# A change to a kernel

A Trainium2 kernel in raw Bass for eight cores. Each change is traced through the code before it is run; then its result is given, and at the end why.

## The inputs

From the reference program:

~~~python
D_MODEL = 1024
BATCH = 2
SEQ = 8192
DEPTH = 2
D_MIX = D_MODEL
D_GMLP = D_MIX // 2
D_CONV = D_MIX - D_GMLP
GMLP_HEADS = 4
GMLP_HEAD_DIM = D_GMLP // GMLP_HEADS
CHUNK = 128
CONV_WIDTH = 31
CONV_GROUPS = 4
D_IN = 2 * D_GMLP + 2 * D_CONV
N_EXPERTS = 16
N_EXPERT_GROUPS = 4
EXPERTS_PER_GROUP = N_EXPERTS // N_EXPERT_GROUPS
TOP_K = 2
D_EXPERT = D_MODEL // 2
DEEPNORM_ALPHA = (2.0 * DEPTH) ** 0.25
DEEPNORM_BETA = (8.0 * DEPTH) ** -0.25
LN_EPS = 1e-5
kernel_name = "hybrid_gmlp_conformer_grouped_moe_deepnorm"
def setup_inputs(seed: int = 0) -> dict:
    key = jax.random.key(seed)
    ks = jax.random.split(key, 24)
    f32 = jnp.float32
    def nrm(k, shape, scale):
        return jax.random.normal(k, shape, f32) * scale
    return {
        "x": jax.random.normal(ks[0], (BATCH, SEQ, D_MODEL), f32),
        "w_in": nrm(ks[1], (DEPTH, D_MODEL, D_IN), D_MODEL ** -0.5),
        "b_in": nrm(ks[2], (DEPTH, D_IN), 0.02),
        "v_ln_g": 1.0 + nrm(ks[3], (DEPTH, D_GMLP), 0.05),
        "v_ln_b": nrm(ks[4], (DEPTH, D_GMLP), 0.02),
        "w_spatial": nrm(ks[5], (DEPTH, GMLP_HEADS, CHUNK, CHUNK), CHUNK ** -0.5),
        "b_spatial": 1.0 + nrm(ks[6], (DEPTH, GMLP_HEADS, CHUNK), 0.1),
        "conv_w": nrm(ks[7], (DEPTH, CONV_WIDTH, D_CONV), CONV_WIDTH ** -0.5),
        "conv_b": nrm(ks[8], (DEPTH, D_CONV), 0.02),
        "gn_g": 1.0 + nrm(ks[9], (DEPTH, D_CONV), 0.05),
        "gn_b": nrm(ks[10], (DEPTH, D_CONV), 0.02),
        "w_out": nrm(ks[11], (DEPTH, D_MIX, D_MODEL), DEEPNORM_BETA * D_MIX ** -0.5),
        "b_out": nrm(ks[12], (DEPTH, D_MODEL), 0.02),
        "ln1_g": 1.0 + nrm(ks[13], (DEPTH, D_MODEL), 0.05),
        "ln1_b": nrm(ks[14], (DEPTH, D_MODEL), 0.02),
        "w_router": nrm(ks[15], (D_MODEL, N_EXPERTS), D_MODEL ** -0.5),
        "router_bias": nrm(ks[16], (N_EXPERTS,), 0.01),
        "w_gate": nrm(ks[17], (DEPTH, N_EXPERTS, D_MODEL, D_EXPERT), D_MODEL ** -0.5),
        "w_up": nrm(ks[18], (DEPTH, N_EXPERTS, D_MODEL, D_EXPERT), D_MODEL ** -0.5),
        "w_down": nrm(ks[19], (DEPTH, N_EXPERTS, D_EXPERT, D_MODEL), DEEPNORM_BETA * D_EXPERT ** -0.5),
        "ln2_g": 1.0 + nrm(ks[20], (DEPTH, D_MODEL), 0.05),
        "ln2_b": nrm(ks[21], (DEPTH, D_MODEL), 0.02),
    }
~~~

## The kernel

This version passes the check below. Parts that the changes do not touch are left out, as marked.

~~~python
import numpy as np
import concourse.bass as bass
import concourse.mybir as mybir
from concourse.bass_utils import run_bass_kernel_spmd
from contextlib import ExitStack
F32 = mybir.dt.float32
BF16 = mybir.dt.bfloat16
AF = mybir.ActivationFunctionType
ALU = mybir.AluOpType
AX = mybir.AxisListType
D = 1024
DEPTH = 2
NT = 17
TOK = NT * 128
NE = 16
ALPHA = (2.0 * DEPTH) ** 0.25
EPS = 1e-5
CW = 31
CAP = 384
NSLOT = NE * CAP
BIG = 65536.0
NCORES = 8
I32 = mybir.dt.int32
DT_SIZE = {F32: 4, BF16: 2, I32: 4}
CELL = 256
class Op:
    __slots__ = ("eng", "fn", "deps", "dma", "idx", "sig", "sigval", "sem", "semval", "noinst", "t1", "group")
class Sched:
    ENGS = ("pe", "act", "dve", "pool", "sp")
    NDMA = {"pool": 32, "sp": 24, "act": 8}
    def __init__(self, prefix=""):
        self.prefix = prefix
        self.ops = {e: [] for e in self.ENGS}
        self.cells = {}
        self.dma_n = {q: 0 for q in self.NDMA}
        self.free = {e: 0.0 for e in self.ENGS}
        self.dma_free = 0.0
        self.last = None
    @staticmethod
    def _is_chip(ap):
        return type(ap.tensor).__name__ in ("SBTensorHandle", "PSumTensorHandle")
    def _cells(self, ap):
# ... lines 43 to 80 left out
        return res
    def add(self, eng, fn, reads=(), writes=(), dma=False, extra_deps=(), dur=0.1, nbytes=0, group=None):
        op = Op()
        op.eng, op.fn, op.dma, op.sig = eng, fn, dma, False
# ... lines 85 to 157 left out
    def tails(self):
        out = []
        for eng in self.ENGS:
            real = [o for o in self.ops[eng] if o.fn is not None and not o.dma and not o.noinst]
            if real:
                out.append(real[-1])
            last = {}
            for o in self.ops[eng]:
                if o.dma:
                    last[o.sem] = o
            out.extend(last.values())
        return out
    def make_sems(self, nc, es):
        sems = {}
        for eng in self.ENGS:
            sems[("eng", eng)] = es.enter_context(nc.semaphore(self.prefix + "s_" + eng))
        for q, k in self.NDMA.items():
            for i in range(min(k, self.dma_n[q])):
                sems[("dma", q, i)] = es.enter_context(nc.semaphore("%sd_%s%d" % (self.prefix, q, i)))
        self.sems = sems
        return sems
    def number(self):
        for eng in self.ENGS:
            cnt = 0
            for op in self.ops[eng]:
                if op.sig and not op.dma:
                    cnt += 1
                    op.sigval = cnt
    def emit(self, nc, block):
        block.tensor(self.runner("pe"))
        block.scalar(self.runner("act"))
        block.vector(self.runner("dve"))
        block.gpsimd(self.runner("pool"))
        block.sync(self.runner("sp"))
    def wait_all(self, e, ops):
        for d in ops:
            if d.dma:
                e.wait_ge(self.sems[("dma",) + d.sem], d.semval)
            else:
                e.wait_ge(self.sems[("eng", d.eng)], d.sigval)
    def runner(self, eng):
            lst = self.ops[eng]
            sems = self.sems
            def body(e):
                waited = {}
                for op in lst:
                    for d in op.deps:
                        if d.dma:
                            key, val = ("dma",) + d.sem, d.semval
# ... lines 207 to 211 left out
                    if op.dma:
                        key = ("dma",) + op.sem
                        prev = op.semval - 16
                        if prev > 0 and waited.get(key, 0) < prev:
                            e.wait_ge(sems[key], prev)
                            waited[key] = prev
# ... lines 218 to 224 left out
                        ins.then_inc(sems[("dma",) + op.sem], 16)
# ... lines 226 to 229 left out
    def __init__(self, ap_f32, words):
        self.base = ap_f32
        self.words = words
        self.off = 0
    def reset(self, off=0):
        self.off = off
    def alloc(self, shape, dtype):
        n = 1
        for s in shape[1:]:
            n *= s
        nbytes = n * DT_SIZE[dtype]
        nbytes = (nbytes + CELL - 1) // CELL * CELL
        w = nbytes // 4
        assert self.off + w <= self.words, ("arena overflow", self.off, w, self.words)
        v = self.base[0:shape[0], self.off:self.off + w]
        self.off += w
        if dtype != F32:
            v = v.bitcast(dtype)
        v = v[:, 0:n]
        if len(shape) == 2:
            return v
        names = "abcdefg"[: len(shape) - 1]
        pat = "p (" + " ".join(names) + ") -> p " + " ".join(names)
        kw = {names[i]: shape[i + 1] for i in range(len(names) - 1)}
        return v.rearrange(pat, **kw)
class Run:
    def __init__(self, S):
        self.S = S
        self.ths = []
        self.now = 0.0
    def spawn(self, gen, t=None):
        self.ths.append([self.now if t is None else t, gen, None])
    def go(self):
        while self.ths:
            best = None
            for th in self.ths:
                if th[2] is not None:
                    r = th[2]()
                    if r is None:
                        continue
                    th[0] = max(th[0], r)
                    th[2] = None
                if best is None or th[0] < best[0]:
                    best = th
            assert best is not None, "no thread can go on"
            self.now = best[0]
            self.S.last = None
            try:
                y = next(best[1])
            except StopIteration:
                self.ths.remove(best)
                continue
            if y is None:
                if self.S.last is not None:
                    best[0] = max(best[0], self.S.last.t1)
            elif callable(y):
# ... lines 286 to 288 left out
class Ring:
    def __init__(self, items):
        self.items = [[0.0, x] for x in items]
    def poll(self):
        return min(t for (t, _) in self.items) if self.items else None
    def get(self):
        yield self.poll
        while not self.items:
            yield self.poll
        it = min(self.items, key=lambda q: q[0])
        self.items.remove(it)
        return it[1]
    def put(self, x, t):
        self.items.append([t, x])
NB = 256
NU = 16
NPRE = 11
STAGED = (0, 1, 2, 3, 6, 8, 10, 12)
UNIT = 8192
ORDER = tuple((q % 4) * 4 + q // 4 for q in range(16))
NJ = CAP // 128
NSEG = NSLOT // 128
def build_program():
    nc = bass.Bass("TRN2", target_bir_lowering=False, dynamic_dma_scratch_size=8192)
    x1b = [nc.dram_tensor("x1b", [TOK, D], BF16).ap()] * DEPTH
    gd = [nc.dram_tensor("gd%d" % l, [NSLOT, 2], F32).ap() for l in range(DEPTH)]
    wst = [[nc.dram_tensor("wst%d_%d" % (l, u), [128, 4096], BF16).ap() for u in range(3 * len(STAGED))] for l in range(DEPTH)]
    x1d = nc.dram_tensor("x1d", [TOK, D], F32).ap()
    dr = {}
    def din(name, shape):
        dr[name] = nc.dram_tensor(name, list(shape), F32, kind="ExternalInput").ap()
        return dr[name]
    x_d = din("x", (TOK, D))
# ... lines 322 to 343 left out
    out_d = nc.dram_tensor("out", [2048, D], F32, kind="ExternalOutput").ap()
    S = Sched()
    RUN = Run(S)
    AW = 181248 // 4
    blocks = [(0, 1)] + [(1 + 2 * b, 2) for b in range(8)]
    nblk = len(blocks)
    with ExitStack() as es:
        def sb(name, shape, dt):
            return es.enter_context(nc.sbuf_tensor(name, list(shape), dt))
        ident = sb("ident", (128, 128), F32)
        identb = sb("identb", (128, 128), BF16)
        cmat = sb("cmat", (128, 128), F32)
# ... lines 356 to 388 left out
        l2g_bc, l2b_bc = lnp[:, 2 * D:3 * D], lnp[:, 3 * D:4 * D]
        prm = [dict(pcol=sb("pcol", (128, 64), F32), cwc=sb("cwc", (128, 124), F32),
                    WmT=sb("WmT", (128, 4, 128), BF16), Ch=sb("Ch", (128, 4, 128), F32),
                    brow=sb("brow", (65, 1536), BF16))] * DEPTH
        arena_t = sb("arena", (128, AW), F32)
        ps = es.enter_context(nc.psum_tensor("ps", [128, 8, 512], F32))
        A = Arena(arena_t[:, :], AW)
        units = [A.alloc((128, 4096), BF16) for _ in range(NU)]
        moe0 = A.off
        def unit3(u, k):
            return units[u].rearrange("p (k f) -> p k f", k=k)
# ... lines 400 to 402 left out
        xTb = [A.alloc((128, 8, NB), BF16) for _ in range(2)]
        dk_flat = A.alloc((128, 4 * 4096), BF16)
        Dk = [dk_flat[:, cc * CW * 128:(cc + 1) * CW * 128].rearrange("p (k c) -> p k c", c=128) for cc in range(4)]
# ... lines 406 to 428 left out
        ybR = Ring([6, 7])
        def ncols(ap):
            n = 1
            for (_, c) in list(ap.ap)[1:]:
                n *= int(c)
            return n
        def mm(out, lhsT, rhs, start, stop, tp=None):
            d = max(0.06, ncols(rhs) * 0.00047 * (4 if rhs.dtype == F32 else 1))
            if tp is None:
                return S.add("pe", lambda e: e.matmul(out, lhsT, rhs, start=start, stop=stop),
                             reads=[lhsT, rhs], writes=[out], dur=d)
            return S.add("pe", lambda e: e.matmul(out, lhsT, rhs, start=start, stop=stop, tile_position=tp),
                         reads=[lhsT, rhs], writes=[out], dur=d)
        def tr(out, in_, idn):
            return S.add("pe", lambda e: e.transpose(out, in_, idn), reads=[in_, idn], writes=[out],
                         dur=0.24 if in_.dtype == F32 else 0.13)
        tset = [None]
        SETS = {AF.Gelu_apprx_tanh: "g", AF.Tanh: "g", AF.Sqrt: "q", AF.Exp: "e", AF.Silu: "s"}
        def act(out, in_, func, bias=None, scale=None):
            kw = {}
            if bias is not None:
                kw["bias"] = bias
            if scale is not None:
                kw["scale"] = scale
            d = 0.24 + ncols(out) / 1200.0
            st = SETS.get(func)
            if st is not None and st != tset[0]:
                tset[0] = st
                d += 1.3
            return S.add("act", lambda e: e.activation(out=out, in_=in_, func=func, **kw),
                         reads=[in_, bias, scale], writes=[out], dur=d)
        def vdur(eng, out, two):
            n = ncols(out)
            if eng == "pool":
                return 0.2 + n * (0.0021 if two else 0.0012)
            return 0.16 + n / 960.0
        def tsc(eng, out, in0, s1, s2, op0, op1=None):
            d = vdur(eng, out, False)
            if op1 is None:
                return S.add(eng, lambda e: e.tensor_scalar(out=out, in0=in0, scalar1=s1, scalar2=None, op0=op0),
                             reads=[in0, s1], writes=[out], dur=d)
            return S.add(eng, lambda e: e.tensor_scalar(out=out, in0=in0, scalar1=s1, scalar2=s2, op0=op0, op1=op1),
                         reads=[in0, s1, s2], writes=[out], dur=d)
        def stt(out, in0, scalar, in1, op0, op1):
            return S.add("dve", lambda e: e.scalar_tensor_tensor(out=out, in0=in0, scalar=scalar, in1=in1, op0=op0, op1=op1),
                         reads=[in0, scalar, in1], writes=[out], dur=vdur("dve", out, True))
        def tt(eng, out, in0, in1, op):
            return S.add(eng, lambda e: e.tensor_tensor(out=out, in0=in0, in1=in1, op=op),
                         reads=[in0, in1], writes=[out], dur=vdur(eng, out, True))
        def cp(eng, out, in_):
            if eng == "act":
                return act(out, in_, AF.Copy)
            return S.add(eng, lambda e: e.tensor_copy(out=out, in_=in_), reads=[in_], writes=[out],
                         dur=vdur(eng, out, False))
        def any_cp(out, in_):
            return cp("act" if S.free["act"] <= S.free["dve"] else "dve", out, in_)
        def red(out, in_, op):
            return S.add("dve", lambda e: e.tensor_reduce(out=out, in_=in_, axis=AX.X, op=op), reads=[in_], writes=[out],
                         dur=0.16 + ncols(in_) / 960.0)
        def recip(out, in_):
            return S.add("dve", lambda e: e.reciprocal(out=out, in_=in_), reads=[in_], writes=[out],
                         dur=0.1 + ncols(in_) / 150.0)
        def dma(q, out, in_, after=(), nbytes=0, group=None):
            return S.add(q, lambda e: e.dma_start(out=out, in_=in_), reads=[in_], writes=[out], dma=True,
                         extra_deps=after, dur=0.6 if q == "pool" else 0.3, nbytes=nbytes, group=group)
        def memset(eng, ap, val):
            return S.add(eng, lambda e: e.memset(ap, val), writes=[ap], dur=0.2)
        def bn_stats(out, in_):
            return S.add("dve", lambda e: e.bn_stats(out=out, in_=in_), reads=[in_], writes=[out],
                         dur=0.1 + ncols(in_) / 860.0)
        def bn_aggr(out, in_):
            return S.add("dve", lambda e: e.bn_aggr(out=out, in_=in_), reads=[in_], writes=[out], dur=0.2)
        def poolpow(out, in_, k):
            return S.add("pool", lambda e: e.tensor_tensor(out=out, in0=in_, in1=mhalf[:, 0:k], op=ALU.pow),
                         reads=[in_, mhalf[:, 0:k]], writes=[out], dur=0.55)
        memset("pool", ident[:, :], 1.0)
        def asel(out, pattern, base, cm):
            S.add("pool", lambda e: e.affine_select(out=out, in_=out, pattern=pattern, compare_op=ALU.is_ge,
                                                    fill=0.0, base=base, channel_multiplier=cm),
                  reads=[out], writes=[out], dur=0.4)
# ... lines 509 to 532 left out
        def set_bound(e):
            bound[0] = e.alloc_register("slot_bound")
            e.reg_mov(bound[0], NSLOT - 1)
            bound[1] = e.alloc_register("token_bound")
            e.reg_mov(bound[1], TOK - 1)
        S.add("pool", set_bound)
        S.ops["pool"][-1].noinst = True
        F = {}
        def T1():
            return S.last.t1 if S.last is not None else RUN.now
        def W(key):
            return lambda: F.get(key)
        def done(key):
            F[key] = T1()
        def params_thread(l):
            P = prm[l]
# ... lines 549 to 561 left out
            q = "act" if l == 0 else "sp"
            for (r0, src) in ((0, b_in_d), (16, cb_d), (20, gg_d), (24, gb_d), (28, vg_d)):
                n = 16 if r0 == 0 else 4
                dma(q, stA[r0:r0 + n, :], src[l].rearrange("(r p) -> r p", p=128), nbytes=8192, group=("stA", l))
            dma(q, stB[0:124, :], cw_d[l].rearrange("k (c p) -> (k c) p", p=128), nbytes=65536)
            dma(q, wsp[:, :, :], wsp_d[l].rearrange("h i j -> i h j"), nbytes=262144)
# ... lines 568 to 572 left out
            if l == 0:
                F["early"] = [o for o in S.ops["act"] if o.dma] + [o for o in S.ops["sp"] if o.dma]
            else:
                yield RUN.now + 40.0
# ... lines 577 to 579 left out
            yield
            cp("dve", pc[:, 0:32], ps[:, bk, 0:32])
            cp("dve", P["cwc"][:, :], ps[:, bk, 128:252])
            yield
            mm(ps[:, bk, 0:4], cmat[:, :], pc[:, 16:20], True, True)
            yield
            cp("dve", pc[:, 32:36], ps[:, bk, 0:4])
            tsc("dve", pc[:, 36:40], pc[:, 12:16], 0.5, None, ALU.mult)
            tsc("dve", pc[:, 40:48], pc[:, 20:28], 0.5, None, ALU.mult)
            done(("cwc", l))
            yield
            S.add("pool", lambda e, w=wsp: e.affine_select(out=w[:, :, :], in_=w[:, :, :], pattern=[[0, 4], [-1, 128]],
                                                           compare_op=ALU.is_ge, fill=0.0, base=0, channel_multiplier=1),
                  reads=[wsp[:, :, :]], writes=[wsp[:, :, :]], dur=1.0)
            yield
            pb = ps[:, bk, :].rearrange("p (a b) -> p a b", a=4)
            for h in range(4):
                tr(pb[:, h, :], wsp[:, h, :], ident[:, :])
            yield
            cp("dve", P["WmT"][:, :, :], pb)
            cp("dve", WmT32[:, :, :], pb)
            yield
            for h in range(4):
                mm(pb[:, h, :], bcb[:, h * 128:(h + 1) * 128], WmT32[:, h, :], True, False)
                mm(pb[:, h, :], ones_row[0:1, :], bs_row[0:1, h, :], False, True)
            yield
            cp("dve", P["Ch"][:, :, :], pb)
            banks.put(bk, T1())
            yield
            for half in range(2):
                for r in (0, 32, 64):
                    rf = rowf[:, half * 768:half * 768 + 768]
                    cp("dve", rt[:, :], rf)
                    cp("dve", P["brow"][r:r + 1, half * 768:(half + 1) * 768], rt[r:r + 1, :])
                    if r < 64:
                        tt("dve", rf, rf, rt[:, :], ALU.subtract)
                    yield
            done(("params", l))
            l1_load(l)
            if l > 0:
                l2_load(l - 1)
        def l2_load(l):
            dma("sp", l2g_bc, l2g_d[l].partition_broadcast(128), nbytes=524288)
            dma("sp", l2b_bc, l2b_d[l].partition_broadcast(128), nbytes=524288)
        def l1_load(l):
            dma("sp", l1g_bc, l1g_d[l].partition_broadcast(128), nbytes=524288)
            dma("sp", l1b_bc, l1b_d[l].partition_broadcast(128), nbytes=524288)
        def uready(l, u):
            return W(("uf", l, u))
        def load_unit(u, src, after=()):
            return dma("pool", units[u].rearrange("p (a b) -> p a b", a=2), src.rearrange("p (a b) -> p a b", a=2),
                       after=after, nbytes=2 << 20)
        def weights_thread(l):
            if l == 0:
                yield (lambda: 0.0 if "early" in F else None)
            for (u, src) in ((0, w_in_d[l, 3]), (1, w_in_d[l, 2]), (2, w_in_d[l, 0]), (3, w_in_d[l, 1]),
                             (9, w_out_d[l, 0]), (10, w_out_d[l, 1])):
                if l > 0:
                    yield W(("un", l - 1, u))
                load_unit(u, src, F["early"] if l == 0 else ())
                F[("w", l, u)] = T1()
                yield 0.0
        def fill_thread():
            yield 60.0
            for q in range(DEPTH):
                fills.append(dma("act", gd[q].rearrange("(a p) o -> a p o", p=128), gseg[:, :, :], nbytes=49152))
            mm(ps[:, 7, 0:1], utri[:, :], onesb[:, 0:1], True, True)
            cp("dve", pidx[:, :], ps[:, 7, 0:1])
            for bi, (i0, T) in enumerate(blocks):
                for j in range(T):
                    tsc("pool", gab_a[0][:, 2 * bi + j, :, 1], pidx[:, 0:1].to_broadcast([128, 2]), (i0 + j) * 128.0, None, ALU.add)
                yield RUN.now + 3.0
            cp("pool", gab_a[1][:, 2:, :, 1], gab_a[0][:, 2:, :, 1])
            F["fills"] = RUN.now
        def dk_thread(l):
            yield W(("cwc", l))
            if l > 0:
                for u in (5, 6, 7, 8):
                    yield W(("un", l - 1, u))
            cw3 = prm[l]["cwc"][:, :].rearrange("p (k c) -> p k c", c=4)
            for cc in range(4):
                for (k0, k1) in ((0, 16), (16, CW)):
                    nk = k1 - k0
                    tt("dve", Dk[cc][:, k0:k1, :], cmat[:, :].unsqueeze(1).to_broadcast([128, nk, 128]),
                       cw3[:, k0:k1, cc].unsqueeze(2).to_broadcast([128, nk, 128]), ALU.mult)
                    yield
                done(("dk", l, cc))
        def igather(out, idx, src, after):
            return S.add("pool", lambda e: e.indirect_dma_start(
                out=out, out_offset=None, in_=src, in_offset=bass.IndirectOffsetOnAxis(ap=idx, axis=0),
                bounds_check=bound[1], oob_is_err=False), reads=[idx], writes=[out], dma=True, extra_deps=after,
                dur=1.2, nbytes=1 << 18)
        def iscatter_add(dst, idx, in_, after):
            return S.add("pool", lambda e: e.indirect_dma_start(
                out=dst, out_offset=bass.IndirectOffsetOnAxis(ap=idx, axis=0), in_=in_, in_offset=None,
                bounds_check=bound[1], oob_is_err=False, compute_op=ALU.add), reads=[idx, in_], writes=[], dma=True,
                extra_deps=after, dur=1.6, nbytes=3 << 18)
        def iscatter(dst, idx, in_, after, nbytes):
            return S.add("pool", lambda e: e.indirect_dma_start(
                out=dst, out_offset=bass.IndirectOffsetOnAxis(ap=idx, axis=0), in_=in_, in_offset=None,
                bounds_check=bound[0], oob_is_err=False), reads=[idx, in_], writes=[], dma=True, extra_deps=after,
                dur=1.1, nbytes=nbytes)
        def ln_tile(xt, g_bc, b_bc, eps, split=False):
            q = yield from lnq.get()
            st, mv, r = q
            for c in range(2):
                bn_stats(st[:, 6 * c:6 * c + 6], xt[:, c * 512:(c + 1) * 512])
            yield
            bn_aggr(mv[:, :], st[:, :])
            yield
            tsc("dve", mv[:, 1:2], mv[:, 1:2], eps, None, ALU.add)
            yield
            poolpow(r[:, 0:1], mv[:, 1:2], 1)
            yield
            tsc("dve", r[:, 1:2], mv[:, 0:1], r[:, 0:1], -1.0, ALU.mult, ALU.mult)
            yield
            if split:
                for c in range(2):
                    act(xt[:, c * 512:c * 512 + 512], xt[:, c * 512:c * 512 + 512], AF.Identity, bias=r[:, 1:2], scale=r[:, 0:1])
                lnq.put(q, T1())
                for c in range(2):
                    v = slice(c * 512, c * 512 + 512)
                    tt("dve", xt[:, v], xt[:, v], g_bc[:, v], ALU.mult)
                    tt("dve", xt[:, v], xt[:, v], b_bc[:, v], ALU.add)
                return
            act(xt, xt, AF.Identity, bias=r[:, 1:2], scale=r[:, 0:1])
            lnq.put(q, T1())
            yield
            tt("pool" if S.free["pool"] + 1.4 < S.free["dve"] else "dve", xt, xt, g_bc, ALU.mult)
            yield
            tt("dve", xt, xt, b_bc, ALU.add)
            yield
        def bc3(a2, k):
            return a2.unsqueeze(2).to_broadcast([128, a2.shape[1], k])
        def bc1(a2, t):
            return a2.unsqueeze(1).to_broadcast([128, t, a2.shape[1]])
        def route_block(l, bi, T, last):
            nx = [0]
            def tmp(n, dt=F32):
                q = nx[0]
                nx[0] += 1
                v = rsc[:, q * 96:q * 96 + 96]
                if dt != F32:
                    v = v.bitcast(dt)
                return v[:, 0:n]
            def t3(a):
                return a.rearrange("p (t e) -> p t e", t=T)
            def g3(a):
                return a.rearrange("p (g e) -> p g e", e=4)
            E, G = T * NE, T * 4
# ... lines 730 to 732 left out
            mx, sm = tmp(T), tmp(T)
            ex, sc, sel, k1, e1, e2 = tmp(E), tmp(E), tmp(E), tmp(E), tmp(E), tmp(E)
            m1, m2, gk = tmp(G), tmp(G), tmp(G)
            eb = tmp(E, BF16)
            ab = tmp(2 * T)
            red(mx, lgv, ALU.max)
            tt("dve", t3(ex), lgv, bc3(mx, NE), ALU.subtract)
            yield
            act(ex, ex, AF.Exp)
            yield
            red(sm, t3(ex), ALU.add)
# ... lines 744 to 747 left out
            def first_max(m, srcv, eq):
                red(m, g3(srcv), ALU.max)
                tt("dve", g3(k1), g3(srcv), bc3(m, 4), ALU.is_equal)
                tt("dve", g3(k1), g3(k1), bc1(pri[:, :], G), ALU.mult)
                red(gk, g3(k1), ALU.max)
                tt("dve", g3(eq), g3(k1), bc3(gk, 4), ALU.is_equal)
            first_max(m1, sel, e1)
            yield
# ... lines 756 to 806 left out
            if bi == 0:
                tsc("dve", ab, ab, pmbig[:, 0:1], None, ALU.add)
            tsc("dve", idxs[:, 0:T, :], ab3, 1.0, None, ALU.subtract)
            yield
            tt("dve", sc, ex, ok, ALU.mult)
            tt("dve", cov[:, 0:T, :], t3(ex), t3(sc), ALU.subtract)
            tt("dve", rk, rk, sc, ALU.mult)
            red(gv3[:, :, 1], t3(rk), ALU.add)
            red(gv3[:, :, 0], t3(sc), ALU.add)
            tt("dve", gv3[:, :, 0], gv3[:, :, 0], gv3[:, :, 1], ALU.subtract)
            yield
        x1_stores = [{} for _ in range(DEPTH)]
# ... lines 819 to 825 left out
        def mixer(l):
            P = prm[l]
            pcol, WmT, Ch, brow = P["pcol"], P["WmT"], P["Ch"], P["brow"]
            full = [bi for bi in range(nblk) if not (l > 0 and bi == 0)]
            X = {}
            def cols(bi):
                return (96, 32) if bi not in full else (0, 128 * blocks[bi][1])
            def in_tile(bi, j, i):
                xt = yield from xR.get()
                X[i] = xt
                if l == 0:
                    dma("sp", xt, x_d[i * 128:(i + 1) * 128, :], nbytes=1 << 19)
                else:
                    after = [d for g in range(4) for d in y_adds[l - 1][g][-NJ:]]
                    x1_reads[l - 1][i] = dma("sp", xt, x1d[i * 128:(i + 1) * 128, :], after=after, nbytes=1 << 19)
                yield
                if l > 0:
                    yield from ln_tile(xt, l2g_bc, l2b_bc, EPS / ALPHA ** 2)
                xc = yield from xciR.get()
                cp("act", xc, xt)
                yield
                bk = yield from banks.get()
                pt = ps[:, bk, :].bitcast(BF16).rearrange("p (a b) -> p a b", a=8)
                for k in range(8):
                    tr(pt[:, k, :], xc[:, k * 128:(k + 1) * 128], identb[:, :])
                xciR.put(xc, T1())
                yield
                any_cp(xTb[bi % 2][:, :, j * 128:(j + 1) * 128], pt)
                banks.put(bk, T1())
                done(("xT", l, bi, j))
                if bi not in full:
                    xR.put(xt, T1())
            def x_thread():
                for bi in range(nblk):
                    i0, T = blocks[bi]
                    if bi >= 2:
                        yield W(("pdone", l, bi - 2))
                        yield W(("vdone", l, bi - 2))
                    for j in range(T):
                        RUN.spawn(in_tile(bi, j, i0 + j))
                    yield 0.0
            def x_ready(bi):
                return lambda: (max(F[("xT", l, bi, j)] for j in range(blocks[bi][1]))
                                if all(("xT", l, bi, j) in F for j in range(blocks[bi][1])) else None)
            def h_evict(bi, cc, bk, n, sg):
                hh = hbufs[bi % 2][:, cc, 30:30 + n]
                pg, pa = ps[:, bk, 0:n], ps[:, bk, 256:256 + n]
                act(sg[:, 0:n], pg, AF.Tanh, bias=pcol[:, 36 + cc:37 + cc], scale=0.5)
                yield
                tsc("pool", sg[:, 0:n], sg[:, 0:n], 0.5, 0.5, ALU.mult, ALU.add)
                yield
                stt(hh, pa, pcol[:, 8 + cc:9 + cc], sg[:, 0:n], ALU.add, ALU.mult)
# ... lines 878 to 880 left out
                if bi == 0:
                    tsc("dve", hh, hh, hm[:, 0:1], None, ALU.mult)
                    yield
                if bi + 1 < nblk:
                    if bi - 1 in full:
                        yield W(("conv", l, bi - 1, cc // 2))
                    cp("pool", hbufs[(bi + 1) % 2][:, cc, 0:30], hbufs[bi % 2][:, cc, n:n + 30])
                done(("h", l, bi, cc))
            def p_thread():
                for bi in range(nblk):
                    yield x_ready(bi)
                    c0, n = cols(bi)
                    if bi == 0:
                        memset("pool", hbufs[0][:, :, 0:30], 0.0)
                    for cc in range(4):
                        if bi >= 2 and bi - 2 in full:
                            yield W(("conv", l, bi - 2, cc // 2))
                        sg = yield from sgR.get()
# ... lines 899 to 1025 left out
            def u_evict(bi, f2, bk, n):
                for q in range(2):
                    fc = 2 * f2 + q
                    act(guT[0][:, fc, 0:n], ps[:, bk, q * 256:q * 256 + n], AF.Gelu_apprx_tanh, bias=pcol[:, fc:fc + 1])
                banks.put(bk, T1())
                done(("u", l, bi, f2))
                yield
# ... lines 1033 to 1069 left out
            def o_tile(bi, j, bk):
# ... lines 1071 to 1081 left out
                def xb_out():
                    cp("act", xb, xt)
                    xb_stores[l].append(dma("sp", x1b[l][i * 128:(i + 1) * 128, :], xb, nbytes=1 << 18))
                    xbR.put(xb, T1())
# ... lines 1086 to 1088 left out
                for h in range(2):
# ... lines 1090 to 1093 left out
                    yield
                    any_cp(x32[:, 4 * h:4 * h + 4, :], pb)
                    banks.put(b2, T1())
                    yield
# ... lines 1098 to 1104 left out
                yield
                cp("dve", lg_t[:, 2 * (bi % 6) + j, :], ps[:, b2, 0:NE])
                banks.put(b2, T1())
                done(("lg", l, bi, j))
            def b_thread():
                for bi in full:
                    T = blocks[bi][1]
# ... lines 1112 to 1115 left out
                    for b2 in (bi - 6, bi - 5, bi - 4):
                        if bi >= 6 and b2 in full:
                            yield W(("routed", l, b2))
                    for j in range(T):
                        bk = yield from opair.get()
                        for hf in range(2):
                            for k in range(8):
                                mm(ps[:, bk + hf, :], y[:, k, j * 128:(j + 1) * 128], wo[hf][:, k, :], k == 0, False)
                            mm(ps[:, bk + hf, :], onesb[0:65, :], brow[:, 512 + hf * 512:1024 + hf * 512], False, True)
                            if hf == 0:
                                yield
                        RUN.spawn(o_tile(bi, j, bk), T1())
                        yield
                    done(("bo", l, bi))
                F[("uf", l, 9)] = F[("uf", l, 10)] = F[("bo", l, nblk - 1)]
            def r_thread():
                if l == 0:
                    yield W("fills")
                for bs in ((0,), (1, 2), (3, 4, 5), (6, 7, 8)):
                    if bs[0] not in full:
                        continue
                    tiles = [(b2, j) for b2 in bs for j in range(blocks[b2][1])]
                    for (b2, j) in tiles:
                        yield W(("lg", l, b2, j))
                    yield from route_block(l, bs[0], len(tiles), bs[-1] == nblk - 1)
                    for b2 in bs:
                        done(("routed", l, b2))
                    for (b2, j) in tiles:
                        for h in range(2):
                            gscat[l].append(iscatter(gd[l], idxs_a[l][:, 2 * b2 + j, h:h + 1],
                                                     gab_a[l][:, 2 * b2 + j, h, :], fills, 1 << 13))
                    yield
                red(flagf[:, :], cnt_a[l][:, :], ALU.max)
                tsc("dve", flag_a[l][:, :], flagf[:, :], float(CAP), None, ALU.is_gt)
                done(("routing", l))
            for th in (x_thread, p_thread, a_thread, v_thread, b_thread, r_thread):
                RUN.spawn(th())
        staged = [{} for _ in range(DEPTH)]
        def usrc(l, u):
            e_, m = divmod(u, 3)
            return (wg_d, wu_d, wd_d)[m][l, ORDER[e_]]
        def stage_thread(l):
            if l == 0:
                yield W("fills")
            yield RUN.now + (20.0 if l == 0 else 60.0)
            n = 0
            for u in range(3 * NE):
                if u // 3 not in STAGED:
                    continue
                staged[l][u] = (wst[l][n], dma("pool", wst[l][n].rearrange("p (a b) -> p a b", a=2),
                                               usrc(l, u).rearrange("p (a b) -> p a b", a=2), nbytes=3 << 20))
                n += 1
                yield RUN.now + 13.0
        def moe(l):
            G = {}
            mixed = W(("go", l))
            def first_rows(u):
                return xd_reads[l][:6] if NPRE <= u < NU else []
            def load_thread():
                for u in range(3 * NE):
                    if u < NU:
                        yield uready(l, u) if u < NPRE else (lambda: RUN.now if len(xd_reads[l]) >= 6 else None)
                    else:
                        yield (lambda u=u: G.get(("read", u - NU)))
                    if u // 3 in STAGED:
                        yield (lambda u=u: RUN.now if u in staged[l] else None)
                        src, op = staged[l][u]
                        dma("sp" if u < 11 else "pool", units[u % NU], src, after=[op] + first_rows(u), nbytes=1 << 20)
                    else:
                        load_unit(u % NU, usrc(l, u), first_rows(u))
                    G[("u", u)] = T1()
                    yield 0.0
            def s0_thread():
                yield mixed
                for it in xiR.items:
                    memset("dve", it[1], 0.0)
                yield (lambda: G.get("gate"))
                for e_ in range(NE):
                    xg = yield from xgR.get()
                    G[("xg", e_)] = xg
                    for j in range(NJ):
                        xi = yield from xiR.get()
                        q = ORDER[e_] * NJ + j
# ... lines 1199 to 1201 left out
            def gate_thread():
                yield mixed
                dma("act", gseg[:, :, :], gd[l].rearrange("(a p) o -> a p o", p=128), after=gscat[l], nbytes=49152)
                yield
                bk = yield from banks.get()
                tr(ps[:, bk, 0:NSEG], gseg[:, :, 0], ident[0:NSEG, 0:NSEG])
                tr(ps[:, bk, 128:128 + NSEG], gseg[:, :, 1], ident[0:NSEG, 0:NSEG])
                yield
                cp("dve", tcol[:, :], ps[:, bk, 128:128 + NSEG])
                cp("dve", gcol[:, :], ps[:, bk, 0:NSEG])
                banks.put(bk, T1())
                G["gate"] = T1()
            def s0_tile(e_, j, xi, xg):
                bk = yield from banks.get()
                pt = ps[:, bk, :].bitcast(BF16).rearrange("p (a b) -> p a b", a=8)
                for k in range(8):
                    tr(pt[:, k, :], xi[:, k * 128:(k + 1) * 128], identb[:, :])
                xiR.put(xi, T1())
                yield
                any_cp(xg[:, :, j * 128:(j + 1) * 128], pt)
                banks.put(bk, T1())
                G[("xgt", e_, j)] = T1()
            def s1_evict(e_, fc, bg, bu, h_):
                sg = yield from sbR.get()
                act(sg, ps[:, bg, 0:CAP], AF.Silu)
                banks.put(bg, T1())
                yield
                tt("dve", h_[:, fc, :], sg, ps[:, bu, 0:CAP], ALU.mult)
                banks.put(bu, T1())
                sbR.put(sg, T1())
                G[("h", e_, fc)] = T1()
# ... lines 1233 to 1252 left out
            def s2_evict(e_, j, hf, bk, yo, eng):
                q = ORDER[e_] * NJ + j
                g = gcol[:, q:q + 1]
                dst = yo[:, hf * 512:(hf + 1) * 512]
                if eng == "act":
                    act(dst, ps[:, bk, :], AF.Copy, scale=g)
                else:
                    tsc("dve", dst, ps[:, bk, :], g, None, ALU.mult)
                ybR.put(bk, T1())
                G[("y", e_, j, hf)] = T1()
                yield
            def y_store(e_, j, yo, eng):
                for hf in range(2):
                    yield (lambda hf=hf: G.get(("y", e_, j, hf)))
                q, g = ORDER[e_] * NJ + j, ORDER[e_] // 4
                prev = y_adds[l][g][:len(y_adds[l][g]) - len(y_adds[l][g]) % NJ]
                y_adds[l][g].append(iscatter_add(x1d, tcol[:, q:q + 1], yo,
                                                 prev[-NJ:] if prev else [x1_stores[l][i] for i in x1_stores[l]]))
                yoR.put(yo, T1())
                if sum(len(y_adds[l][a]) for a in range(4)) == NE * NJ:
                    F[("stored", l)] = T1()
# ... lines 1274 to 1295 left out
            def free_thread():
                last = {q % NU: q for q in range(3 * NE)}
                for u in sorted(range(11), key=lambda u: last[u]):
                    yield (lambda u=u: G.get(("read", last[u])))
                    F[("un", l, u)] = G[("read", last[u])]
            def go_thread():
                yield W(("routing", l))
                fallback(l)
                F[("go", l)] = RUN.now
# ... lines 1305 to 1311 left out
        def fallback(l):
            R = Sched("f%d_" % l)
# ... lines 1314 to 1326 left out
            wd_v = fw[2].rearrange("p (k f) -> p k f", k=4)
            def radd(eng, fn, reads, writes, dma=False, after=()):
                return R.add(eng, fn, reads=reads, writes=writes, dma=dma, extra_deps=after)
            def rmm(out, lhsT, rhs, start, stop):
                radd("pe", lambda e: e.matmul(out, lhsT, rhs, start=start, stop=stop), [lhsT, rhs], [out])
            def rdma(q, out, in_, after=()):
                return radd(q, lambda e: e.dma_start(out=out, in_=in_), [in_], [out], dma=True, after=after)
            t0 = 0 if l == 0 else 1
# ... lines 1335 to 1349 left out
            for e_ in range(NE):
                for (w_, src) in zip(fw, (wg_d, wu_d, wd_d)):
                    rdma("pool", w_.rearrange("p (a b) -> p a b", a=2), src[l, e_].rearrange("p (a b) -> p a b", a=2))
                for (c0, n) in fblocks:
                    for fc in range(4):
# ... lines 1355 to 1359 left out
                        sg_, h_ = fsg[:, 0:n], fh[:, fc, 0:n]
                        radd("act", lambda e, o=sg_, s_=pg: e.activation(out=o, in_=s_, func=AF.Silu), [pg], [sg_])
                        radd("dve", lambda e, o=h_, a_=sg_, b_=pu: e.tensor_tensor(out=o, in0=a_, in1=b_, op=ALU.mult),
                             [sg_, pu], [h_])
                    for j in range(n // 128):
                        i = (c0 + j * 128) // 128
                        xt = ft[i % 2]
                        rdma("sp", xt, x1d[i * 128:(i + 1) * 128, :], after=[stored[i]] if i in stored else [])
                        for hf in range(2):
                            for fc in range(4):
# ... lines 1370 to 1374 left out
                        radd("dve", lambda e, o=xt2, a_=ps[:, 4:6, :], s_=cv: e.scalar_tensor_tensor(
                            out=o, in0=a_, scalar=s_, in1=o, op0=ALU.mult, op1=ALU.add),
                            [ps[:, 4:6, :], cv, xt2], [xt2])
                        stored[i] = rdma("sp", x1d[i * 128:(i + 1) * 128, :], xt)
            ends = R.tails()
            for d in ends:
                if not d.dma:
                    d.sig = True
            fl = flag_a[l][0:1, 0:1]
            def hook(eng):
                def fn(e):
                    reg = e.value_load(fl)
                    with e.If(reg > 0):
                        S.wait_all(e, entry)
                        R.runner(eng)(e)
                        R.wait_all(e, ends)
                return fn
            for eng in Sched.ENGS:
                S.add(eng, hook(eng), reads=[fl], writes=[], dur=0.5)
                S.ops[eng][-1].noinst = True
            fb_regions.append(R)
        out_dmas = []
        def final(l):
            A.reset()
            tiles = [A.alloc((128, D), F32) for _ in range(16)]
            def tile(bi, j, i):
                xt = tiles[i - 1]
                yield W(("un", l, (i - 1) // 2))
                yield W(("stored", l))
                dma("sp" if j == 0 else "act", xt, x1d[i * 128:(i + 1) * 128, :],
                    after=[d for g in range(4) for d in y_adds[l][g][-NJ:]], nbytes=1 << 19)
                yield
                yield from ln_tile(xt, l2g_bc, l2b_bc, EPS / ALPHA ** 2)
                out_dmas.append(dma("sp", out_d[(i - 1) * 128:i * 128, :], xt, nbytes=1 << 19))
            for bi in range(1, nblk):
                i0, T = blocks[bi]
                for j in range(T):
                    RUN.spawn(tile(bi, j, i0 + j))
        dma("sp", hm[:, :], hm_d)
        dma("sp", wr[:, :, :], wr_d.rearrange("(k p) e -> p k e", p=128), nbytes=65536)
        dma("sp", rb_bc[:, :], rb_d.partition_broadcast(128), nbytes=8192)
        RUN.spawn(params_thread(0))
        RUN.spawn(params_thread(1))
        RUN.spawn(fill_thread())
        RUN.spawn(weights_thread(0))
        RUN.spawn(dk_thread(0))
        for l in range(DEPTH):
            mixer(l)
            ft = moe(l)
            def next_thread():
                yield W(("go", l))
                RUN.spawn(ft())
                if l + 1 < DEPTH:
                    RUN.spawn(weights_thread(l + 1))
                    RUN.spawn(dk_thread(l + 1))
                else:
                    final(l)
                    yield RUN.now + 150.0
                    l2_load(l)
            RUN.spawn(next_thread())
            RUN.spawn(stage_thread(l))
            RUN.go()
        S.add("sp", None, extra_deps=out_dmas + S.tails())
        S.number()
        S.make_sems(nc, es)
# ... lines 1440 to 1445 left out
_NC = None
def kernel(**inputs):
    global _NC
    if _NC is None:
        _NC = build_program()
    x = np.ascontiguousarray(np.asarray(inputs["x"], dtype=np.float32))
    shared = {k: np.ascontiguousarray(np.asarray(v, dtype=np.float32)) for k, v in inputs.items() if k != "x"}
    def by_rows(w, k, cols):
        lead = w.shape[:-2]
        n = len(lead)
        w = w.reshape(lead + (k, 128, w.shape[-1] // cols, cols))
        w = w.transpose(tuple(range(n)) + (n + 2, n + 1, n, n + 3))
        return np.ascontiguousarray(w.reshape(lead + (w.shape[n], 128, k * cols)))
# ... lines 1459 to 1481 left out
~~~

## The check

Each version is built for the chip and then run in the instruction-level simulator with its race detector on. The run must end, and the outputs must be finite and agree with the reference within bounds. A version can fail by a data race, a semaphore race, a deadlock, NaN or inf, wrong values, a read of memory that it has not written, or a refusal by the build. The simulator fills memory that was never written with NaN and refuses most reads of bytes that still belong to an earlier tile.

## Change 1, to the kernel above

~~~diff
--- before.py
+++ after.py
@@ -303,7 +303,7 @@
 NB = 256
 NU = 16
 NPRE = 11
-STAGED = (0, 1, 2, 3, 6, 8, 10, 12)
+STAGED = (4, 5, 7, 8, 10, 11, 13, 14)
 UNIT = 8192
 ORDER = tuple((q % 4) * 4 + q // 4 for q in range(16))
 NJ = CAP // 128
@@ -457,6 +457,10 @@
                 d += 1.3
             return S.add("act", lambda e: e.activation(out=out, in_=in_, func=func, **kw),
                          reads=[in_, bias, scale], writes=[out], dur=d)
+        def acc(out, in_, func, bias, accum):
+            kw = {} if bias is None else {"bias": bias}
+            return S.add("act", lambda e: e.activation(out=out, in_=in_, func=func, accum_out=accum, **kw),
+                         reads=[in_, bias], writes=[out, accum], dur=0.34 + ncols(out) / 1000.0)
         def vdur(eng, out, two):
             n = ncols(out)
             if eng == "pool":
@@ -606,13 +610,14 @@
             cp("dve", P["Ch"][:, :, :], pb)
             banks.put(bk, T1())
             yield
+            be = "pool" if l == 0 else "dve"
             for half in range(2):
                 for r in (0, 32, 64):
                     rf = rowf[:, half * 768:half * 768 + 768]
-                    cp("dve", rt[:, :], rf)
-                    cp("dve", P["brow"][r:r + 1, half * 768:(half + 1) * 768], rt[r:r + 1, :])
+                    cp(be, rt[:, :], rf)
+                    cp(be, P["brow"][r:r + 1, half * 768:(half + 1) * 768], rt[r:r + 1, :])
                     if r < 64:
-                        tt("dve", rf, rf, rt[:, :], ALU.subtract)
+                        tt(be, rf, rf, rt[:, :], ALU.subtract)
                     yield
             done(("params", l))
             l1_load(l)
@@ -630,13 +635,13 @@
             return dma("pool", units[u].rearrange("p (a b) -> p a b", a=2), src.rearrange("p (a b) -> p a b", a=2),
                        after=after, nbytes=2 << 20)
         def weights_thread(l):
-            if l == 0:
-                yield (lambda: 0.0 if "early" in F else None)
             for (u, src) in ((0, w_in_d[l, 3]), (1, w_in_d[l, 2]), (2, w_in_d[l, 0]), (3, w_in_d[l, 1]),
                              (9, w_out_d[l, 0]), (10, w_out_d[l, 1])):
                 if l > 0:
                     yield W(("un", l - 1, u))
-                load_unit(u, src, F["early"] if l == 0 else ())
+                if l == 0 and u == 2:
+                    yield (lambda: 0.0 if "early" in F else None)
+                load_unit(u, src, F["early"] if l == 0 and u > 1 else ())
                 F[("w", l, u)] = T1()
                 yield 0.0
         def fill_thread():
@@ -679,15 +684,26 @@
                 out=dst, out_offset=bass.IndirectOffsetOnAxis(ap=idx, axis=0), in_=in_, in_offset=None,
                 bounds_check=bound[0], oob_is_err=False), reads=[idx, in_], writes=[], dma=True, extra_deps=after,
                 dur=1.1, nbytes=nbytes)
-        def ln_tile(xt, g_bc, b_bc, eps, split=False):
+        junk_t = [None]
+        def ln_tile(xt, g_bc, b_bc, eps, split=False, tail=0):
             q = yield from lnq.get()
             st, mv, r = q
-            for c in range(2):
-                bn_stats(st[:, 6 * c:6 * c + 6], xt[:, c * 512:(c + 1) * 512])
-            yield
-            bn_aggr(mv[:, :], st[:, :])
-            yield
-            tsc("dve", mv[:, 1:2], mv[:, 1:2], eps, None, ALU.add)
+            if tail == 2:
+                acc(junk_t[0], xt, AF.Identity, None, mv[:, 0:1])
+                yield
+                tsc("dve", mv[:, 0:1], mv[:, 0:1], 1.0 / D, None, ALU.mult)
+                tsc("dve", st[:, 0:1], mv[:, 0:1], -1.0, None, ALU.mult)
+                yield
+                acc(junk_t[0], xt, AF.Square, st[:, 0:1], mv[:, 1:2])
+                yield
+                tsc("dve", mv[:, 1:2], mv[:, 1:2], 1.0 / D, eps, ALU.mult, ALU.add)
+            else:
+                for c in range(2):
+                    bn_stats(st[:, 6 * c:6 * c + 6], xt[:, c * 512:(c + 1) * 512])
+                yield
+                bn_aggr(mv[:, :], st[:, :])
+                yield
+                tsc("dve", mv[:, 1:2], mv[:, 1:2], eps, None, ALU.add)
             yield
             poolpow(r[:, 0:1], mv[:, 1:2], 1)
             yield
@@ -705,7 +721,7 @@
             act(xt, xt, AF.Identity, bias=r[:, 1:2], scale=r[:, 0:1])
             lnq.put(q, T1())
             yield
-            tt("pool" if S.free["pool"] + 1.4 < S.free["dve"] else "dve", xt, xt, g_bc, ALU.mult)
+            tt("pool" if S.free["pool"] + 1.4 < S.free["dve"] and not tail else "dve", xt, xt, g_bc, ALU.mult)
             yield
             tt("dve", xt, xt, b_bc, ALU.add)
             yield
@@ -850,7 +866,8 @@
                     tr(pt[:, k, :], xc[:, k * 128:(k + 1) * 128], identb[:, :])
                 xciR.put(xc, T1())
                 yield
-                any_cp(xTb[bi % 2][:, :, j * 128:(j + 1) * 128], pt)
+                (cp("act", xTb[bi % 2][:, :, j * 128:(j + 1) * 128], pt) if l == 0 and bi < 2 else
+                 any_cp(xTb[bi % 2][:, :, j * 128:(j + 1) * 128], pt))
                 banks.put(bk, T1())
                 done(("xT", l, bi, j))
                 if bi not in full:
@@ -1131,7 +1148,7 @@
             def r_thread():
                 if l == 0:
                     yield W("fills")
-                for bs in ((0,), (1, 2), (3, 4, 5), (6, 7, 8)):
+                for bs in ((0,), (1, 2), (3, 4, 5), (6, 7), (8,)):
                     if bs[0] not in full:
                         continue
                     tiles = [(b2, j) for b2 in bs for j in range(blocks[b2][1])]
@@ -1180,7 +1197,7 @@
                     if u // 3 in STAGED:
                         yield (lambda u=u: RUN.now if u in staged[l] else None)
                         src, op = staged[l][u]
-                        dma("sp" if u < 11 else "pool", units[u % NU], src, after=[op] + first_rows(u), nbytes=1 << 20)
+                        dma("sp", units[u % NU], src, after=[op] + first_rows(u), nbytes=1 << 20)
                     else:
                         load_unit(u % NU, usrc(l, u), first_rows(u))
                     G[("u", u)] = T1()
@@ -1397,6 +1414,7 @@
         def final(l):
             A.reset()
             tiles = [A.alloc((128, D), F32) for _ in range(16)]
+            junk_t[0] = A.alloc((128, D), F32)
             def tile(bi, j, i):
                 xt = tiles[i - 1]
                 yield W(("un", l, (i - 1) // 2))
@@ -1404,7 +1422,10 @@
                 dma("sp" if j == 0 else "act", xt, x1d[i * 128:(i + 1) * 128, :],
                     after=[d for g in range(4) for d in y_adds[l][g][-NJ:]], nbytes=1 << 19)
                 yield
-                yield from ln_tile(xt, l2g_bc, l2b_bc, EPS / ALPHA ** 2)
+                if i % 2:
+                    yield from ln_tile(xt, l2g_bc, l2b_bc, EPS / ALPHA ** 2, tail=1)
+                else:
+                    yield from ln_tile(xt, l2g_bc, l2b_bc, EPS / ALPHA ** 2, tail=2)
                 out_dmas.append(dma("sp", out_d[(i - 1) * 128:i * 128, :], xt, nbytes=1 << 19))
             for bi in range(1, nblk):
                 i0, T = blocks[bi]
~~~

### Trace

1. The hunks in order.
- `STAGED`: a different set of eight experts; touches `wst`, `staged`, `load_thread`.
- `acc`: a new ScalarE helper with `accum_out`; declares reads `in_`, `bias`, writes `out`, `accum`.
- `be`: the `brow` split (`rt`, `rowf`, `brow`) moves to pool for layer 0.
- `weights_thread`: units 0 and 1 of layer 0 no longer follow `F["early"]`.
- `ln_tile`: `tail==2` forms mean and variance from sums taken on ACT, using `mv`, `st[:, 0:1]`, `junk_t`; any `tail` forces the gain multiply to DVE.
- `in_tile`: the `xTb` copy is forced to ACT for layer 0, `bi<2`.
- `r_thread`: group (6,7,8) splits into (6,7) and (8,).
- `load_thread`: every staged reload issues from sp.
- `final`: a 17th arena tile `junk_t[0]`; odd `i` uses tail 1, even `i` tail 2.

2. `_cells`, most of `add`, part of `runner`, the shapes of `rt`, `rowf`, `lnq` and the middle of `route_block` are left out. The printed signature shows that SBUF and PSUM operands go in as `reads`/`writes` and DRAM order goes in as `extra_deps`.

3. `STAGED`. The length stays 8, so `wst` has 24 entries per layer and `n` runs 0..23. Staged u are now 12-17, 21-26, 30-35, 39-44. Units 0..10 take `load_unit(u % NU, usrc(l, u), first_rows(u))` on pool, which casts fp32 to bf16; the Trainium skill, "DMA: Bandwidth & Descriptors", ties casting to the GpSimd queue, and that is the queue used. Each staged reload still carries `after=[op]`, the staging DMA that writes `wst[l][n]`. Can the builder's threads stall? `u in staged[l]` depends only on `stage_thread`, which waits on `fills` and time; it fills all 24 keys.

4. Staged reloads on sp. `wst` and `units` are both BF16, so no cast is asked of the hardware queue. Does a blocked reload at the head of sp close a cycle? Each `S.add` depends only on ops added earlier and `runner` walks each list in add order, so all waits point backwards in one global order. The recycle wait `prev = op.semval - 16` also points to an earlier DMA. For u=12..15, `first_rows(u)` gives `xd_reads[l][:6]`, added before the reload because of the yield on `len(xd_reads[l]) >= 6`. For u=16, 30, 44 the yield on `G[("read", u - NU)]` puts the reload after the readers of units 0, 14, 12 in add order. No cycle forms.

5. `be = "pool"`. Operands are `rt`, `rowf`, `brow`; `rowf` is subtracted in place and filled in the parameter loads, `brow` is an `sb` tensor, so no PSUM name appears in these lines. Trip r=0: `rt` takes `rf`, `brow[0:1]` takes `rt[0:1]`, `rf -= rt`. Trip r=32 the same on partition 32; r=64 copies only. Start partitions 0, 32, 64 are equal for input and output. Is pool-to-pool order a risk? The Trainium skill, "GPSIMD Engine Reference", warns that consecutive Pool instructions do not order different cores. Every read here is of the partition the same core wrote: core 0 for row 0, core 2 for row 32, core 4 for row 64. The reads and writes are also declared through `cp` and `tt`. Layer 1's DVE pass over the shared `rt` and `brow` meets layer 0's pool pass through the same declared operands. The subtract mixes `rf` with `rt`, whose dtype line is left out; this remains a small risk of a refusal.

6. `weights_thread`. Order is u = 0, 1, 2, 3, 9, 10. For l=0: u=0 and 1 pass `()`; at u=2 the thread waits for `"early" in F`; 2, 3, 9, 10 pass `F["early"]`, which then exists. What did the removed wait protect? The early DMAs write `stA`, `stB`, `wsp` and others whose allocation is left out. If they lay in units 0 or 1 the destinations are still declared as `writes=[out]`, but an overwrite before use would matter. The printed arena lines place mixer buffers after `moe0`, past all 16 units, and `early` lists only DMAs, not their consumers, so it never guarded those readers. It acts as a bandwidth order.

7. `junk_t` space. Each tile is 1024×4 = 4096 bytes; 16 tiles fill 0..65535, junk takes 65536..69631, below 181248. A unit is 8192 bytes, so junk is the first half of unit 8. Is unit 8 still in use? Its last load is u=40 (40 % 16 = 8). Every tile yields on `W(("stored", l))`, set when all 48 `y_adds` are added; each follows its expert's down matmuls, so all readers of unit 8 precede the first `acc` in add order. `writes=[out, accum]` then orders the junk write after them. Junk is only written, by ACT, never read.

8. Tail 2 arithmetic. First `acc`: `mv[:,0]` = Σx. DVE scales by 1/1024 to the mean, then `st[:,0]` = −mean. Second `acc`: Square of (x − mean), since the Trainium skill, "ScalarE: Activation LUTs", gives `func(scale*in + bias)`; the sum lands in `mv[:,1]`. Then /1024 + eps, the same quantity as the `bn_aggr` path. `poolpow` and `r[:,1] = -mean*rstd` follow unchanged. Writers before reads: `mv[:,0]` by acc, `st[:,0]` by tsc, `mv[:,1]` by acc, all declared. `bias=None` in `reads` matches `act`. Does `accum_out` start from zero? The Trainium skill does not say; the call uses the builder's default, and this is an open risk. Ring reuse: `lnq.put` follows the last read of `r`, and `mv`, `st` were read before it.

9. Routing split. Groups give T = 1, 4, 6, 4, 2. `lg_t` slots `2*(bi%6)+j`: blocks 6, 7 use 0..3, block 8 uses 4, 5, both contiguous. `tmp` needs E = 64 or 32, under 96. `last` is true only for (8,), as `bs[-1] == 8`. `b_thread` waits on `routed` of blocks 0..4 at most (bi=8: 2, 3, 4), all set by earlier groups. New neighbours: the scatters of (6,7) read `idxs_a` rows 12..15, while group (8,) writes rows 16, 17. `gate_thread`, which goes on only after `routing`, waits on all of `gscat[l]`. How counts carry between groups is left out; the loop already passes each group only `bi`, `T`, `last`.

10. Forcing ACT or DVE picks one of the engines already chosen between; ACT reads bf16 PSUM `pt`, and `banks.put(bk, T1())` still follows.

11. Weighing. No printed line shows an unordered access, a cycle or an overflow. The riskiest new access is the junk write into unit 8, closed by `yield W(("stored", l))` with `writes=[out, accum]`. Residual risks are the accumulator's start value, the pool subtract's dtypes and unseen staging addresses. The forecast is a pass.

Verdict before the run: it passes the check (chance of passing: 77 in 100).

### Result

The version failed with a data race.

~~~text
RaceCondition: Serialization hazard (Pool instruction with Q7 core 0 reading SBUF partitions 32-47 then Pool instruction with Q7 core 2 reading SBUF partitions 32-47): the earlier instruction is Pool instruction #23 and engine Pool is only synchronized with Pool instructions through #22 when the current instruction issues; two Q7 cores both reading, or both writing, the same 16 SBUF partitions at the same time can corrupt data and hang the Pool engine (seen on trn2 hardware). Make the Pool engine wait for the earlier instruction's completion before it issues the current one.
Earlier instruction:
I-39498 :  PL TensorCopy out=[dt.bfloat16@brow_set+49152:[[1536, 1], [1, 768]]] in=[dt.bfloat16@lnp_set+265216:[[8192, 1], [1, 768]]] 
Current instruction:
I-39499 :  PL TensorTensor out=[dt.float32@lnp_set:[[4096, 65], [1, 768]]] in=[dt.float32@lnp_set:[[4096, 65], [1, 768]], dt.bfloat16@lnp_set+3072:[[8192, 65], [1, 768]]] op=AluOpType.subtract  update:S[s_pool]++1
~~~

## Trying a fix

Both messages' instructions belong to trip half=0, r=32 of the `be` loop. Offset 49152 is 32*1536 in `brow`; 265216 is 32*8192+3072 in `rt`. The `brow` copy starts at partition 32, and Pool counts cores from the operand's start, so core 0 reads 32-47. The next line, `tt(be, rf, rf, rt[:, :], ALU.subtract)`, starts at 0 over 65 partitions, so core 2 reads 32-47. Step 5 gave row 32 to core 2 in both. The two reads of `rt` create no dependency; Pool is synchronized only through #22. `be = "pool"` set it off. At r=64, core 0 meets core 4 of the next full copy. The repair must keep Pool operands starting at 0: the offset row copy returns to DVE, which closes all trips; the full-height copies and subtractions stay on Pool.

~~~diff
--- before.py
+++ after.py
@@ -616,5 +616,5 @@
                     rf = rowf[:, half * 768:half * 768 + 768]
                     cp(be, rt[:, :], rf)
-                    cp(be, P["brow"][r:r + 1, half * 768:(half + 1) * 768], rt[r:r + 1, :])
+                    cp("dve", P["brow"][r:r + 1, half * 768:(half + 1) * 768], rt[r:r + 1, :])
                     if r < 64:
                         tt(be, rf, rf, rt[:, :], ALU.subtract)
~~~

In this loop Pool now touches only `rt` and `rf` from partition 0, so each core keeps the same 16 partitions. The DVE copy declares its read of `rt` and write of `brow`, so it waits for Pool's `rt`, and Pool's next overwrite of `rt` waits for it. No space changes. The failure may still have hidden another fault, such as `accum_out`, the early loads of units 0 and 1, or the tail; a pass is likelier than not. Chance of passing: 77 in 100.

The patched version passed the check.

The run confirms that the `brow` row copy on Pool was the fault; the patch cures it, and the patched version was not run on a chip. It gives up Pool for that copy in layer 0. "The repair must keep Pool operands starting at 0" is too strong: a Pool wait would also do. The `r` 64 clash is doubtful: the next full copy overwrites the `rt` that the `brow` copy reads, and that declared overlap may already make Pool wait. Both this and the declared `rt` waits rest on left-out lines of `add` and `runner`. `acc` and the early loads passed, untested alone.

## Why change 1 failed

The rule comes from the message: two Q7 cores may not both read, or both write, the same 16 partitions at once, and an order is needed even where no data passes between the instructions. The message reports corruption and hangs on trn2. Before the change the copies and subtractions of this loop ran on DVE, where no Q7 cores are involved.

The trace in hindsight. Step 5 visited the right lines and closed them wrongly: "Every read here is of the partition the same core wrote: core 0 for row 0, core 2 for row 32, core 4 for row 64." It assumed that the core follows the absolute partition, and it tested only write-then-read pairs. "The reads and writes are also declared" does not cover two readers of `rt`. The printed code shows the mismatch: `rt[r:r + 1, :]` starts at `r`, while its Pool neighbour reads `rt[:, :]` from 0.

Step 3's list is incomplete: u = 11, 18-20, 27-29, 36-38 and 45-47 also take `load_unit`. Step 6 says that the printed arena lines place the mixer buffers past all 16 units, which they do not show: lines 400 to 402 are left out, and for layer 1 `dk_thread` waits on units 5 to 8 before it writes `Dk`, which points to an overlap with those units. The patched version keeps that hunk and passes.

Step 11's "No printed line shows an unordered access" is false: the `brow` copy and the subtraction after it are printed, and nothing orders their two reads of `rt`. It ranked the junk write first. The patched version keeps it, `acc` and the Pool subtract (fp32 with bf16), so those doubts did not decide the simulator result.

To carry over. When a run of instructions moves from DVE to Pool, compare the start partitions of Pool instructions that have no wait between them and touch the same 16 partitions, read against read and write against write included. Where a slice starting at partition 32 and a taller operand starting at 0 are both read, or both written, by Pool on partitions 32-47, a wait or an explicit drain between them, operands that start at the same partition, or another engine is needed.
